# A change to a kernel

A Trainium2 kernel in raw Bass. Each change is traced through the code before it is run; then its result is given, and at the end why.

## The inputs

From the reference program:

~~~python
D_MODEL = 1024
BATCH = 1
SEQ = 512
DEPTH = 2
N_A_LAYERS = DEPTH // 2
N_B_LAYERS = DEPTH - N_A_LAYERS
D_FF = 4 * D_MODEL
NORM_EPS = 1e-6
CHUNK = 128
SGU_WIDTH = D_MODEL
SGU_GROUPS = 8
SGU_GROUP_DIM = SGU_WIDTH // SGU_GROUPS
N_HEADS = 16
N_KV_HEADS = 4
HEADS_PER_GROUP = N_HEADS // N_KV_HEADS
HEAD_DIM = D_MODEL // N_HEADS
CMP_BLOCK = 32
CMP_STRIDE = 16
CMP_HIDDEN = 4 * HEAD_DIM
SEL_BLOCK = 64
N_SELECT = 16
WINDOW = 512
Q_BLOCK = 16
N_BRANCH = 3
FORCE_SCORE = 1e4
DEPTH_2 = 1
D_MIX = D_MODEL
SB_HEADS = 8
SB_HEAD_DIM = 64
SB_WIDTH = SB_HEADS * SB_HEAD_DIM
DF_HEADS = 4
DF_HEAD_DIM = 64
DF_V_DIM = 2 * DF_HEAD_DIM
DF_QK_WIDTH = DF_HEADS * 2 * DF_HEAD_DIM
DF_WIDTH = DF_HEADS * DF_V_DIM
IN_COLS = 4 * SB_WIDTH + 2 * DF_QK_WIDTH + 2 * DF_WIDTH
BLOCK_Q = 128
EPS = 1e-6
_drawn_inputs = setup_inputs
def setup_inputs(seed=0):
    out = dict(first_inputs(seed))
    for name, value in second_inputs(seed + 1).items():
        if name != "x":
            out[name + "_2"] = value
    return out
def setup_inputs(seed=0):
    import zlib
    import numpy as np
    out = dict(_drawn_inputs(seed))
    spreads = {}
    factors = {'a_ln_b': 3.959,
     'cmp_b1': 6.476,
     'cmp_b2': 3.415,
     'norm_g_2': 8.0,
     'b_ada_2': 8.0,
     'q_norm_g_2': 8.0,
     'k_norm_g_2': 8.0,
     'lambda_q1_2': 4.761,
     'lambda_k1_2': 8.0,
     'lambda_q2_2': 64.0,
     'lambda_k2_2': 64.0,
     'subln_g_2': 36.606}
    for name, (base, spread) in spreads.items():
        noise = np.random.default_rng([zlib.crc32(name.encode()), seed]).standard_normal(out[name].shape)
        drawn = base * np.exp(spread * noise) if base else spread * noise
        out[name] = __import__('jax').numpy.asarray(drawn.astype(out[name].dtype))
    for name, factor in factors.items():
        out[name] = (out[name] * factor).astype(out[name].dtype)
    return out
~~~

## The kernel

This version passes the check below. Parts that the changes do not touch are left out, as marked.

~~~python
import math
import numpy as np
import concourse.bass as bass
from concourse import mybir
F32 = mybir.dt.float32
F32R = mybir.dt.float32r
BF16 = mybir.dt.bfloat16
ALU = mybir.AluOpType
ACT = mybir.ActivationFunctionType
AX_X = mybir.AxisListType.X
RADD = bass.bass_isa.ReduceOp.add
P = 128
T, D = 512, 1024
# ... lines 14 to 20 left out
HEADS, GROUPS, HD = 16, 4, 64
CMP, CMP_STRIDE, CMP_BLOCK = 31, 16, 32
LAM_INIT = 0.8 - 0.6 * math.exp(-0.3 * 0)
# ... lines 24 to 26 left out
Q_POS, Q_B2, Q_QG, Q_KG, Q_SUB, PAR2 = 0, 32, 33, 34, 35, 36
# ... lines 28 to 47 left out
SV_CHUNK, SG_CHUNK, DF_CHUNK, OUT_CHUNK = 48, 49, 50, 54
# ... lines 49 to 52 left out
def program(nc, x, c, ada_w, ada_b, norm_g, a_w_in, a_ln_g, a_ln_b, a_w_s, a_b_s, a_w_out, kv_ada_w,
# ... lines 54 to 57 left out
    def at(name, shape, dt, offset):
        return nc.alloc_sbuf_tensor_at(name, shape, dt, offset=offset)
# ... lines 60 to 63 left out
    X, _ = sb("X", [P, TT, D])
# ... lines 65 to 71 left out
    WH, o_w = sb("WH", [P, 4, 2048], F32R)
    MRAW, o_mraw = sb("MRAW", [P, 2, 4, 512])
    MACC, o_macc = sb("MACC", [P, 512])
    MROW, _ = sb("MROW", [P, 512])
    GB, _ = sb("GB", [P, 2, 512])
    GATE, o_gate = sb("GATE", [P, 3, D])
    RB, o_rb = sb("RB", [P, 2, 512])
    SQ, _ = sb("SQ", [P, 2, 512])
    sb("RK_END", [P, 32])
    IDENT, _ = sb("IDENT", [P, P])
    C1, _ = sb("C1", [P, PAR1])
    C02, _ = sb("C02", [P, P + PAR2])
    MCOL, _ = sb("MCOL", [P, P])
    AB, _ = sb("AB", [P, 2, 8])
    AB2, _ = sb("AB2", [P, 2, 8])
    SCT, _ = sb("SCT", [P, 2, 8])
    CS, _ = sb("CS", [P, 8])
    ST, _ = sb("ST", [P, 3, 8])
    EPST, _ = sb("EPST", [P, 1])
    GT, o_gt = sb("GT", [P, TT, GROUPS * 4 * 3])
    SM, _ = sb("SM", [P, 48])
    NS, _ = sb("NS", [P, 2, TT])
    ONES, _ = sb("ONES", [P, 1])
# ... lines 95 to 99 left out
    M3 = [at("M3a", [P, 4, 512], F32, o_w + 24576), at("M3b", [P, 4, 512], F32, o_y + 8192)]
# ... lines 101 to 114 left out
    VT = at("VT", [P, 2, TT, GROUPS * HD], F32, o_macc)
    RK = at("RK", [P, 2, 8, 130], F32, o_rb)
    CW1 = [at("CW1k", [P, 16, 256], F32, o_mraw), at("CW1v", [P, 16, 256], F32, o_hid)]
    w_at = [o_w]
    def scratch(name, shape, dt=F32):
        t = at(name, shape, dt, w_at[0])
        w_at[0] += -(-int(np.prod(shape[1:])) * 4 // 32) * 32
        assert w_at[0] <= o_w + 32768
# ... lines 123 to 126 left out
    W2K, W2V = scratch("W2K", [P, 2, 2, HD]), scratch("W2V", [P, 2, HD])
    B2V = scratch("B2V", [CMP, HD])
    KC = scratch("KC", [P, GROUPS, 2, 32], F32R)
    KCh, KCl = KC[:, :, 0, :], KC[:, :, 1, :]
    VC = scratch("VC", [P, GROUPS, 2 * HD])
    MD, IDB = scratch("MD", [P, P], BF16), scratch("IDB", [P, P], BF16)
    MCM = scratch("MCM", [P, TT, 32], BF16)
    assert w_at[0] <= o_w + 16384
    w_at[0] = o_w + 16384
# ... lines 136 to 139 left out
        ("SQT", o_hid), ("SKT", o_hid + 8192), ("SV", o_hid + 16384), ("SG", o_hid + 24576),
        ("DQ", o_y), ("DK", o_y + 8192), ("DG", o_mraw), ("DV", o_mraw + 8192))]
    SQT, SKT, SV, SG, DQ, DK, DG, DV = second
    SBH, SBL = at("SBH", [P, 4, T], F32R, o_hid), at("SBL", [P, 4, T], F32R, o_hid + 8192)
# ... lines 144 to 150 stand in the diff
    LOWER, LOWER_L = (at(n, [P, 768], dt, o_macc + 2048) for n, dt in (("LOWER", F32), ("LOWER_L", F32R)))
    LOWER_H = at("LOWER_H", [P, 640], F32R, o_macc + 5120)
    TRI, NON = (at(n, [P, P], F32R, o_rb + 2048 + 512 * i) for i, n in enumerate(("TRI", "NON")))
    MS, IDS = (at(n, [P, P], BF16, o_rb + 3072 + 256 * i) for i, n in enumerate(("MS", "IDS")))
# ... lines 155 to 165 left out
    def sem(name):
        return nc.alloc_semaphore(name)
    par1_in, par_in, ws_in, ln_in, bs_in = (sem(n) for n in ("par1_in", "par_in", "ws_in", "ln_in", "bs_in"))
    x_in = [sem(f"x_in{tt}") for tt in range(TT)]
    pool_c, ones_c = sem("pool_consts"), sem("ones")
    w_in = [sem(f"w_in{s}") for s in range(4)]
    w_hi, w_lo, w_used = sem("w_hi"), sem("w_lo"), sem("w_used")
    m_in = [sem("m_in0"), sem("m_in1")]
    m3_in, w_first, w_hi0 = [sem("m3_in0"), sem("m3_in1")], sem("w_first"), sem("w_hi_first_half")
    m_acc, m_red, m_c, m_post, gb_in = (sem(n) for n in ("m_acc", "m_red", "m_c", "m_post", "gb_in"))
    full, ev_a, ev_d = sem("full"), sem("ev_a"), sem("ev_d")
    tile_hi, tile_rdy = sem("tile_hi"), sem("tile_rdy")
    cols, act_c, coef = sem("cols"), sem("act_c"), sem("coef")
    n_sq, n_sd, n_rs, n_y, n_x, n_xn, n_full = (sem(n) for n in (
        "n_sq", "n_sd", "n_rs", "n_y", "n_x", "n_xn", "n_full"))
    coef0, x_raw, x_ev = sem("first_coefs"), sem("x_raw"), sem("x_scaled")
    mix_t, mix_w, mix_b, mix_e, mix_cr = (sem("mix_" + n) for n in (
        "turned", "weights", "bias", "bias_moved", "bias_ready"))
    relu_rdy, relu_sq = sem("relu_rdy"), sem("relu_sq")
    n_s1, n_bi, n_g1, n_ev, n_e2, t2_hi, t2_rdy = (sem(n) for n in (
        "n_first_sum", "n_first_bias", "n_first_gated", "n_turned", "n_turned2", "tile2_hi", "tile2_rdy"))
    ln_st, ln_sd, ln_v, mix_c = sem("ln_st"), sem("ln_sd"), sem("ln_v"), sem("mix_c")
    cw0_in, cw1_in = sem("cw0_in"), [sem("cw1_in0"), sem("cw1_in1")]
    cw_in, hc_f, hc_b, hc_r, kc_f, kc_r = (sem(n) for n in (
        "cw_in", "hc_full", "hc_bias", "hc_rdy", "kc_full", "kc_rdy"))
    k_hi, k_lo, kc_full32 = sem("k_hi"), sem("k_lo"), sem("kc_full32")
    vc_zero, vc_copies = sem("nsa_cmp_values_cleared"), sem("nsa_cmp_values_copied")
    a_sh, a_st, a_sc, a_mx, a_nm, a_ex, a_cs, a_rc = (sem("nsa_" + n) for n in (
# ... lines 194 to 201 stand in the diff
        "lam_in", "lam", "sq", "ss", "sd", "r", "n"))
    d_sl, d_sa, d_sb, d_sc, d_nm, d_ex, d_rc, d_nr, d_t, d_pt, d_pv, d_o = (sem("d_" + n) for n in (
        "slope", "staged_a", "staged_b", "scores", "negmax", "exp", "recip", "diff", "turned", "pt", "pv", "out"))
    d_sq, d_ss, d_sd, d_rs, d_on, d_ot, d_f = (sem("d_o_" + n) for n in (
        "sq", "ss", "sd", "rs", "on", "turned", "gated"))
    pool_passed, sync_passed = sem("pool_passed"), sem("sync_passed")
    out_rdy, out_done = sem("out_rdy"), sem("out_done")
    def cols_of(w, at_, n=512):
        return w.rearrange("(k p) n -> p k n", p=P)[:, :, bass.ds(at_, n)]
# ... lines 211 to 220 left out
    FF_MODS = (((), ((0, 0),), ((1, 0), (2, 0)), ((3, 0),), ((0, 1),), ((1, 1),), ((2, 1), (4, 0)), ((3, 1), (0, 2)),
                ((1, 2),), ((2, 2),), ((4, 1), (3, 2)), ((0, 3), (1, 3)), ((2, 3),), ((3, 3),), (), ()),
               ((), ((0, 0),), ((1, 0),), (), ((0, 1),), (), ((1, 1),), (), ((0, 2),), (), ((0, 3),), (), (), (), (), ()))
# ... lines 224 to 229 stand in the diff
        n = Count()
        def half_weight(w, col, u):
            src = w.rearrange("(k p) n -> p k n", p=P)[:, bass.ds(4 * (u % 2), 4), bass.ds(col, 512)]
# ... lines 233 to 246 left out
        def mod(which, chunk, gate=None):
# ... lines 248 to 267 left out
        def rows(dst, at_, src):
            k = src.shape[0]
            sp.dma_start(dst[at_:at_ + k, :], src).then_inc(par1_in if dst is PR1 else par_in, 16)
# ... lines 271 to 285 left out
        for half in range(2):
            s = slice(HD * half, HD * half + HD)
# ... lines 288 to 290 left out
        rows(PR2, Q_SUB, subln_g_2)
# ... lines 292 to 361 left out
        sp.dma_start(B2V[:], cmp_b2[1:2, :].to_broadcast([CMP, HD])).then_inc(cw_in, 16)
# ... lines 363 to 370 left out
        for i, v in enumerate((lambda_q1_2, lambda_q2_2, lambda_k1_2, lambda_k2_2)):
            sp.dma_start(LAM[:, i, :], v.to_broadcast([P, HD])).then_inc(lam_in, 16)
# ... lines 373 to 382 left out
    def pool_program(pool):
# ... lines 384 to 404 left out
        pool.tensor_tensor(flat(MIXC[:]), flat(MIXC[:]), flat(BS[:]), ALU.add).then_inc(mix_cr, 1)
# ... lines 406 to 425 left out
        def stage_hi(pair, e):
            s, q = slice(HD * e, HD * e + HD), 2 * (pair % 2) + e
# ... lines 428 to 431 left out
        def stage_lo(pair, e):
            s, o, q = slice(HD * e, HD * e + HD), slice(HD * (1 - e), HD * (1 - e) + HD), 2 * (pair % 2) + e
            pool.wait_ge(a_sh, 2 * pair + 2)
            pool.tensor_tensor(QS[o, q, :], QT[s, pair, :], QS[s, q, :].bitcast(F32), ALU.subtract).then_inc(a_st, 1)
            pool.wait_ge(a_st, 2 * pair + e + 1)
        def weights(u):
# ... lines 438 to 440 left out
            for at_, br_ in parts(u):
                w, c_ = PB[row(u) % 12][:, at_:at_ + L], 12 + 12 * (S % 2) + 6 * blk + 3 * e + 1 + br_
                pool.tensor_scalar(w, w, SM[:, c_:c_ + 1], None, ALU.mult).then_inc(a_ps, 1)
# ... lines 444 to 451 left out
        pool.tensor_copy(VC[32:64, :, HD:2 * HD], VC[0:32, :, 0:HD]).then_inc(vc_copies, 1)
        pool.wait_ge(vc_copies, 1)
        for S in range(SUPER):
# ... lines 455 to 487 left out
        pool.tensor_copy(MB[:], MBF[:]).then_inc(pool_c, 1)
        pool.memset(BONE[:], 0.0).then_inc(pool_c, 1)
        pool.wait_ge(pool_c, 26)
# ... lines 491 to 496 stand in the diff
            s = slice(HD * e, HD * e + HD)
            o = slice(HD * (1 - e), HD * (1 - e) + HD)
            if h >= 2:
                pool.wait_ge(z_z, 2 * h - 2)
            pool.tensor_copy(ZK[o, 0, :], SKT[s, j, :]).then_inc(z_sk, 1)
# ... lines 502 to 507 stand in the diff
                s, c_ = slice(HD * e, HD * e + HD), slice(256 * half, 256 * half + 256)
                pool.tensor_copy(FQ[s, e, c_], DQ[s, head, c_]).then_inc(staged, 1)
                pool.wait_ge(staged, 3 * head + 1 + e)
            pool.tensor_scalar(SID[:, half, :], IDENT[:], SLP[:, head:head + 1], None, ALU.mult
                               ).then_inc(staged, 1)
            pool.wait_ge(staged, 3 * head + 3)
        pool.wait_ge(z_r, 3 * SB_HEADS)
        pool.memset(FQ[:], 0.0).then_inc(pool_c, 1)
        pool.wait_ge(pool_c, 29)
# ... lines 517 to 522 stand in the diff
                pool.wait_ge(d_sc, 8 * h - 4 + 4 * half)
                stage_df(half, h)
    SUPER, PER = 2 * KT, 7
    UNITS = PER * SUPER
    TURN_LAG, COPY_LAG, VALUES_LAG = 12, 14, 16
    def unit(u):
        S, i = u // PER, u % PER
# ... lines 530 to 536 left out
        S, i, pair, qts, blk, br, e, L = unit(u)
        return ((0, 0), (L, 1)) if br is None else ((0, br),)
    def wide(u):
        S, i, pair, qts, blk, br, e, L = unit(u)
# ... lines 541 to 548 left out
        S, i = u // PER, u % PER
# ... lines 550 to 562 left out
    SB_BANK, SB_COL, SB_AT = (0, 1, 0, 2), (0, 0, P, 0), (0, 512, P, 768)
    SB_PART = ((0, 768, 0), (768, 1280, 1024))
# ... lines 565 to 567 left out
    def act_program(act):
# ... lines 569 to 593 left out
        def scaled(k, src, done):
            if k >= 2:
                act.wait_ge(tile_rdy, k - 1)
            act.activation(RB[:, k % 2, :], src, ACT.Identity, scale=AB[:, 0, k:k + 1],
# ... lines 598 to 742 left out
        def ff(second):
            def relu2(first_k):
                def evict(b, ps):
# ... lines 746 to 749 left out
                    act.activation(RB[:, k % 2, :], ps, ACT.Relu).then_inc(relu_rdy, 1)
                    act.wait_ge(relu_rdy, r + 1)
                    act.activation(HIDh[:, k, :], RB[:, k % 2, :], ACT.Square).then_inc(tile_hi, 1)
# ... lines 753 to 801 left out
        for j in range(2):
            for mo in range(2):
                act.wait_ge(hc_b, 4 * j + 2 * mo + 2)
                act.activation(HC[:, mo, :].rearrange("p (g c) -> p g c", c=CMP),
                               hidden(j, mo)[:, 1:129].rearrange("p (g c) -> p g c", c=32)[:, :, 0:CMP],
                               ACT.Gelu_apprx_tanh, bias=SM[:, 40 + 2 * j + mo:41 + 2 * j + mo]).then_inc(hc_r, 1)
            if j == 0:
                act.wait_ge(kc_f, 1)
                act.wait_ge(pool_c, 8)
                act.activation(KCF[:, :, 0:CMP], PS[:, 3, 0:GROUPS * CMP].rearrange("p (g c) -> p g c", c=CMP),
                               ACT.Identity,
                               bias=C02[:, P + Q_B2:P + Q_B2 + 1]).then_inc(kc_full32, 1)
        def exp(u):
            S, i, pair, qts, blk, br, e, L = unit(u)
            act.wait_ge(a_nm, u + 1)
            if i == 0:
                act.activation(PBC[S % 2][:], PBC[S % 2][:], ACT.Exp, scale=-1.0).then_inc(a_ex, 1)
# ... lines 819 to 822 left out
            for j, (at_, br_) in enumerate(parts(u)):
                c_ = 2 * (u % 4) + j
                a = act.activation(w[:, at_:at_ + L], PS[:, u % 3, at_:at_ + L], ACT.Exp, bias=SM[:, c_:c_ + 1],
                                   accum_out=SM[:, sums + br_:sums + br_ + 1])
            a.then_inc(a_ex, 1)
        def copy(u):
# ... lines 829 to 831 left out
            p = P if u % PER else HD
# ... lines 833 to 841 left out
        for t in range(UNITS + VALUES_LAG + 1):
# ... lines 843 to 846 left out
            S, at_ = (t - VALUES_LAG - PER) // PER, (t - VALUES_LAG) % PER
            if at_ == 0 and 0 <= S < SUPER:
# ... lines 849 to 860 left out
        def hi_two(u):
            if u % 2 == 0:
                act.wait_ge(w_used, u // 2)
            else:
                act.wait_ge(full, 4 * CHUNK_GROUP[(u - 3) // 2] + 4)
            hi(u)
        hi_two(2 * SG_CHUNK)
        chunk(to(lambda b: SV[:, b, :]), split=False)
        hi_two(2 * SG_CHUNK + 1)
        def sb_exp(h, part):
            f, t, _ = SB_PART[part]
            act.wait_ge(z_az, 2 * h + part + 1)
            act.activation(AZ[h % 2][:, f:t], AZ[h % 2][:, f:t], ACT.Exp).then_inc(z_e, 1)
        def sb_log(h, part):
            f, t, _ = SB_PART[part]
            act.wait_ge(z_e, 2 * h + part + 1)
            act.activation(AZ[h % 2][:, f:t], AZ[h % 2][:, f:t], ACT.Ln, bias=1.0).then_inc(z_l, 1)
        def sb_weights(h, i):
            b, f, t = ((1, 512, 768), (0, 0, 512), (2, 768, 1280))[i]
            act.wait_ge(z_r, 3 * h + i + 1)
            act.activation(AZ[h % 2][:, f:t], PS[:, 3 * (h % 2) + b, 0:t - f], ACT.Exp).then_inc(z_a, 1)
        def softplus_hi(h, part):
            f, t, _ = SB_PART[part]
            act.wait_ge(z_sp, 2 * h + part + 1)
            act.activation(SPH[h % 2][:, f:t], AZ[h % 2][:, f:t], ACT.Copy).then_inc(z_sh, 1)
        def lower_hi(h):
            act.wait_ge(z_c, 3 * h + 3)
            act.activation(LOWER_H[:], LOWER[:, 0:640], ACT.Copy).then_inc(z_ch, 1)
# ... lines 889 to 906 left out
                act.activation(DV[:, b, :], PS[:, 7, :], ACT.Copy).then_inc(ev_a, 1)
        def norm_root(i):
            act.wait_ge(dn_ss, i + 1)
# ... lines 910 to 917 stand in the diff
        for part in range(2):
            softplus_hi(0, part)
        gate_raw(1)
        lower_hi(0)
# ... lines 922 to 924 left out
        hi_two(2 * DF_CHUNK)
        gate_unit(3)
        hi_two(2 * DF_CHUNK + 1)
        n.group += 1
        for h in range(SB_HEADS):
            for i in range(3):
                sb_weights(h, i)
            if h < SB_HEADS - 1:
# ... lines 933 to 937 left out
            if h < SB_HEADS - 1:
                for part in range(2):
                    softplus_hi(h + 1, part)
            if h < SB_HEADS - 1:
                lower_hi(h + 1)
            for i in ((h,), (6, 7), ())[max(h - 5, 0)]:
                norm_root(i)
# ... lines 945 to 954 stand in the diff
        def df_exps(n_):
            for u in (2 * n_, 2 * n_ + 1):
                d = u % 6
# ... lines 958 to 961 left out
                act.activation(DB[d][:, 0:L], PS[:, u % 4, 0:L], ACT.Exp, bias=SM[:, u % 4:u % 4 + 1],
                               accum_out=SM[:, 4 + u % 4:5 + u % 4]).then_inc(d_ex, 1)
# ... lines 964 to 970 left out
        df_exps(1)
        for n_ in range(DF_STEPS + 1):
            if n_ + 2 < DF_STEPS:
# ... lines 974 to 979 stand in the diff
        act.wait_ge(d_ss, 4)
        act.activation(SM[:, 24:40], SM[:, 8:24], ACT.Sqrt, scale=1.0 / P, bias=EPST[:]).then_inc(d_sd, 1)
        for h in range(DF_HEADS):
# ... lines 983 to 987 left out
    def evict_raw(copy, done, b, ps):
        j = b // 2
        for e in range(2):
            h = 2 * (b % 2) + e
            two = ps[HD * e:HD * e + HD, :].rearrange("p (c m o) -> p o m c", m=8, o=2)
            for odd in range(2):
                last = copy(RK[HD * odd:HD * odd + HD, j, :, 1 + 32 * h:33 + 32 * h], two[:, odd])
# ... lines 995 to 997 left out
    PSF = PS[:].rearrange("p b n -> p (b n)")
    def column_of(m, count=1):
        at_ = 4 * (m == 8)
        return bank({6: 6, 7: 8, 8: 8, 9: 10}[m], 3)[:, at_:at_ + 4 * count]
    def dve_program(dve):
# ... lines 1003 to 1006 left out
        def lo(u, at_=None):
            dve.wait_ge(w_hi, at_ or u + 1)
            dve.tensor_tensor(WL[:, u % 4, 0:width(u)], RAW[:, u % 4, 0:width(u)],
                              WH[:, wslot(u), 0:width(u)].bitcast(F32), ALU.subtract).then_inc(w_lo, 1)
        def lo_half(u, i):
            s = slice(1024 * i, 1024 * i + 1024)
            dve.wait_ge(*((w_hi0, 1) if u == i == 0 else (w_hi, u + 1)))
            last = dve.tensor_tensor(WL[:, u % 4, s], RAW[:, u % 4, s], WH[:, u % 4, s].bitcast(F32), ALU.subtract)
# ... lines 1015 to 1017 left out
        def split_next():
            lo(2 * n.chunk + 2)
            lo(2 * n.chunk + 3)
        def mod_acc(vec, acc=MACC[:], after=None, part=range(KT), raw=None, m=None):
# ... lines 1022 to 1026 left out
            for k in part:
# ... lines 1028 to 1032 left out
                if k == 0:
                    dve.tensor_scalar(acc, src, vec[:, 0:1], None, ALU.mult).then_inc(m_acc, 1)
                else:
                    dve.wait_ge(m_acc, 8 * m + k)
                    dve.scalar_tensor_tensor(out=acc, in0=src, scalar=vec[:, k:k + 1], in1=acc,
                                             op0=ALU.mult, op1=ALU.add).then_inc(m_acc, 1)
        def mod_post(dst, gate=False):
            m = n.mod
            dve.wait_ge(m_red, m + 1)
            if gate:
                dve.wait_ge(gb_in, 32 * (n.gate + 1))
                dve.tensor_tensor(GB[:, 0, :], GB[:, 0, :], MROW[:], ALU.add).then_inc(m_c, 1)
# ... lines 1045 to 1047 left out
                else:
                    dve.tensor_tensor(dst, GB[:, 0, :], GB[:, 1, :], ALU.mult).then_inc(m_post, 1)
                n.gate += 1
            else:
                v = MROW[:].rearrange("p (a b) -> p a b", a=4)
                t = GB[:, 0, :].rearrange("p (a b) -> p a b", a=4)
                dve.tensor_tensor(t, v, IDENT[:, None, :].to_broadcast([P, 4, P]), ALU.mult).then_inc(m_c, 1)
                dve.wait_ge(m_c, m + 1)
                dve.tensor_reduce(dst, t, AX_X, ALU.add).then_inc(m_post, 1)
# ... lines 1057 to 1089 left out
        def head():
            def normed(tt):
# ... lines 1092 to 1094 left out
                dve.tensor_scalar(V[:, tt, :], X[:, tt, :], ST[:, 2, tt:tt + 1], None, ALU.mult).then_inc(n_xn, 1)
# ... lines 1096 to 1106 left out
            dve.tensor_copy(C02[:], PS[:, 5, 0:P + PAR2]).then_inc(ev_d, 1)
# ... lines 1108 to 1116 left out
            coefs(0, AB, 8, 0, C_NG, slice(0, 4)).then_inc(coef0, 1)
# ... lines 1118 to 1134 left out
            coefs(0, AB, 8, 0, C_NG, slice(4, 8)).then_inc(coef0, 1)
# ... lines 1136 to 1140 left out
        def norm(row, sets, from_psum, mods=()):
# ... lines 1142 to 1146 left out
            else:
                for tt in range(TT):
                    y = Y[:, tt, 0:512]
                    dve.wait_ge(n_s1, gated[0] + tt + 1)
                    dve.tensor_tensor(y, y, GATE[:, row, 0:512], ALU.mult).then_inc(n_g1, 1)
# ... lines 1152 to 1157 left out
            def add(tt):
                y = Y[:, tt, 512:1024]
                if not from_psum:
                    dve.wait_ge(full, 4 * tail + tt + 1)
                    dve.tensor_tensor(y, y, bank(tail, tt), ALU.add).then_inc(ev_d, 1)
            def gate_(tt):
                y = Y[:, tt, 512:1024]
                if from_psum:
                    dve.wait_ge(ev_a, freed(tail)[0] + tt + 1)
                    dve.tensor_tensor(y, bank(tail, tt), GATE[:, row, 512:1024], ALU.mult).then_inc(ev_d, 1)
                else:
                    dve.wait_ge(n_sq, sq[0] + 1)
                    dve.tensor_tensor(y, y, GATE[:, row, 512:1024], ALU.mult).then_inc(n_y, 1)
            def update(tt):
# ... lines 1172 to 1179 left out
                dve.scalar_tensor_tensor(out=X[:, tt, :], in0=Y[:, tt, :], scalar=ST[:, 2, tt:tt + 1],
                                         in1=X[:, tt, :], op0=ALU.mult, op1=ALU.add).then_inc(n_x, 1)
# ... lines 1182 to 1231 left out
        def split(src, dh, dl):
# ... lines 1233 to 1235 left out
            dve.tensor_tensor(dl, src, dh.bitcast(F32), ALU.subtract).then_inc(tile_rdy, 1)
# ... lines 1237 to 1243 left out
        def v_stats(i):
            def evict(b, ps):
                dve.wait_ge(ev_a, freed(n.group)[0] + b + 1)
                dve.bn_stats(LNS[:, b, i, :], V[:, b, 512 * i:512 * i + 512]).then_inc(ln_st, 1)
                if i == 1:
                    dve.wait_ge(ln_st, TT + 2 * b + 1)
                    dve.bn_aggr(SM[:, 2 * b:2 * b + 2], LNS[:, b].rearrange("p a b -> p (a b)")).then_inc(ln_st, 1)
# ... lines 1251 to 1260 left out
        for tt in range(TT):
            dve.tensor_scalar(V[:, tt, :], V[:, tt, :], SM[:, 2 * tt:2 * tt + 1], ST[:, 2, tt:tt + 1],
                              ALU.subtract, ALU.mult).then_inc(ln_v, 1)
        def mixed(k):
# ... lines 1265 to 1267 left out
            dve.scalar_tensor_tensor(out=s.rearrange("p (c t) -> p c t", c=TT),
# ... lines 1269 to 1271 left out
                                     op1=ALU.add).then_inc(mix_c, 1)
            dve.wait_ge(mix_c, 2 * k + 1)
            dve.wait_ge(ev_a, freed(g)[0] - 3 + k % 4)
            dve.tensor_tensor(UT[:, k, :], s, UT[:, k, :], ALU.mult).then_inc(mix_c, 1)
# ... lines 1276 to 1309 left out
        def mixer_out(row, sets, columns=False):
            def gated_half(b, ps):
                dve.wait_ge(m_post, n.mod)
                dve.wait_ge(ev_a, freed(n.group)[0] + b + 1)
                dve.tensor_tensor(Y[:, b, 0:512], ps, GATE[:, row, 0:512], ALU.mult).then_inc(ev_d, 1)
# ... lines 1315 to 1322 left out
        def ff(layer, sets):
            def relu2(first_k):
                def evict(b, ps):
# ... lines 1326 to 1329 left out
                    dve.scalar_tensor_tensor(out=SQ[:, k % 2, :], in0=RB[:, k % 2, :], scalar=1.0,
                                             in1=RB[:, k % 2, :], op0=ALU.mult, op1=ALU.mult).then_inc(relu_sq, 1)
                    dve.wait_ge(relu_sq, relus[0])
                    dve.wait_ge(tile_hi, his[0])
                    dve.tensor_tensor(HIDl[:, k, :], SQ[:, k % 2, :], HIDh[:, k, :].bitcast(F32),
                                      ALU.subtract).then_inc(tile_rdy, 1)
                    dve.sem_inc(ev_d, 1)
                return evict
            def add_y(q, i):
                def evict(b, ps):
# ... lines 1340 to 1343 left out
                    else:
                        dve.tensor_tensor(y, y, ps, ALU.add).then_inc(ev_d, 1)
# ... lines 1346 to 1384 left out
        def kv_br(br):
            def evict(b, ps):
                i = 2 * br + b
                if b < 2:
                    dve.wait_ge(k_hi, i + 1)
                    for e in range(2):
                        s, h = slice(HD * e, HD * e + HD), 2 * b + e
                        dve.tensor_tensor(KDl[s, br, h, :], ps[s, :], KDh[s, br, h, :].bitcast(F32),
                                          ALU.subtract).then_inc(k_lo, 1)
# ... lines 1394 to 1401 left out
        def hidden_bias(j, mo):
# ... lines 1403 to 1405 left out
            dve.tensor_tensor(b, ps[:, 0:1], C1[:, C_B1 + i:C_B1 + i + 1], ALU.add).then_inc(hc_b, 1)
            dve.wait_ge(hc_b, 2 * i + 1)
            dve.tensor_tensor(b, ps[:, 128:129], b, ALU.add).then_inc(hc_b, 1)
# ... lines 1409 to 1414 left out
        dve.tensor_tensor(KCl[:], KCF[:], KCh[:].bitcast(F32), ALU.subtract).then_inc(kc_r, 1)
        hidden_bias(1, 1)
        def compressed_values():
# ... lines 1418 to 1420 left out
            dve.tensor_tensor(VC[0:CMP, :, 0:HD], PS[0:CMP, 4, 0:GROUPS * HD].rearrange("p (g d) -> p g d", g=GROUPS),
                              B2V[:, None, :].to_broadcast([CMP, GROUPS, HD]), ALU.add).then_inc(kc_r, 1)
        def four(t):
            return t.rearrange("p (r c) -> p r c", r=4)
        def negmax(u):
            S, i, pair, qts, blk, br, e, L = unit(u)
            dve.wait_ge(a_sc, u + 1)
            if i == 0:
# ... lines 1429 to 1432 left out
                dve.tensor_reduce(w, two.rearrange("p r k c -> p r c k"), AX_X, ALU.add).then_inc(a_mx, 1)
                dve.wait_ge(a_mx, 2 * S + 1)
                dve.tensor_reduce(SM[:, 8:12], w, AX_X, ALU.max).then_inc(a_mx, 1)
                dve.wait_ge(a_mx, 2 * S + 2)
                dve.scalar_tensor_tensor(out=w, in0=SM[:, 8:12, None].to_broadcast([P, 4, 32]), scalar=FLOOR, in1=w,
                                         op0=ALU.max, op1=ALU.subtract).then_inc(a_nm, 1)
                return
            c_ = 2 * (u % 4)
            if br is None:
                m, v = SM[:, c_:c_ + 2], PS[:, u % 3, 0:2 * L].rearrange("p (h c) -> p h c", h=2)
            else:
                m, v = SM[:, c_:c_ + 1], PS[:, u % 3, 0:L]
# ... lines 1445 to 1450 left out
        def sums_of(S):
            return SM[:, 12 + 12 * (S % 2):24 + 12 * (S % 2)]
        def cmp_col(S):
            return sums_of(S).rearrange("p (r b) -> p r b", b=3)[:, :, 0:1]
        def cmp_sums(S):
            dve.wait_ge(a_ex, PER * S + 1)
            dve.tensor_reduce(cmp_col(S), four(PBC[S % 2][:]), AX_X, ALU.add).then_inc(a_cs, 1)
        def coefs_of(S):
# ... lines 1459 to 1466 left out
            dve.tensor_tensor(s_, GT[:, a:b + 1:b - a, 3 * head:3 * head + 6], s_, ALU.mult).then_inc(a_rc, 1)
        def weights(u):
            S, i, pair, qts, blk, br, e, L = unit(u)
            if i == 0:
                dve.wait_ge(a_rc, 3 * S + 3)
                dve.tensor_tensor(four(PBC[S % 2][:]), four(PBC[S % 2][:]), cmp_col(S).to_broadcast([P, 4, 32]),
                                  ALU.mult).then_inc(a_pc, 1)
                return
            w, c_ = weights_of(u)[:, 0:L], 6 * blk + 3 * e + 1 + br
            dve.tensor_scalar(w, w, sums_of(S)[:, c_:c_ + 1], None, ALU.mult).then_inc(a_pd, 1)
# ... lines 1477 to 1479 left out
        def out_lo(S):
            dve.wait_ge(a_oh, S + 1)
            dve.tensor_tensor(both(HIDl, S), PS[:, 6 + S % 2, 0:2 * P].rearrange("p (t c) -> p t c", c=P),
                              both(HIDh, S).bitcast(F32), ALU.subtract).then_inc(a_ol, 1)
        for t in range(UNITS + VALUES_LAG + 2):
# ... lines 1485 to 1493 left out
            S, at_ = (t - 8) // PER, (t - 8) % PER
            if 0 <= S < SUPER:
                if at_ == 0:
                    coefs_of(S)
                    weights(PER * S)
                elif at_ in (1, 4):
                    weights(PER * S + 3 * (at_ // 4 + 1))
# ... lines 1501 to 1503 left out
            if t == UNITS + 7:
                lo(2 * n.chunk)
# ... lines 1506 to 1509 left out
        lo(2 * n.chunk + 1)
# ... lines 1511 to 1514 left out
        lo(2 * SG_CHUNK)
        lo(2 * SG_CHUNK + 1)
        dve.tensor_scalar(SM[:, 40:41], C02[:, P + Q_QG:P + Q_QG + 1], 0.125, None, ALU.mult).then_inc(lam_c, 1)
        dve.wait_ge(lam_in, 64)
# ... lines 1519 to 1538 stand in the diff
            if h >= 1:
                dve.wait_ge(z_r, 3 * h)
            dve.tensor_copy(LOWER[:].rearrange("p (a b) -> p a b", a=2)[:, :, 0:P], sp[:, P:7 * P].rearrange("p (a b) -> p a b", a=2)[:, :, 0:P]
                            ).then_inc(z_c, 1)
            dve.tensor_tensor(LOWER[:, 512:640], sp[:, 640:768], sp[:, 0:P], ALU.add).then_inc(z_c, 1)
            dve.wait_ge(z_c, 3 * h + 2)
            dve.tensor_tensor(LOWER[:, P:384], sp[:, 256:512], LOWER[:, 384:640], ALU.add).then_inc(z_c, 1)
        def softplus_lo(h, part):
            f, t, _ = SB_PART[part]
            e = h % 2
            dve.wait_ge(z_sh, 2 * h + part + 1)
            if part == 0:
                dve.wait_ge(z_c, 3 * h + 3)
            dve.tensor_tensor(SPL[e][:, f:t], AZ[e][:, f:t], SPH[e][:, f:t].bitcast(F32), ALU.subtract
                              ).then_inc(z_sl, 1)
        def lower_lo(h):
            dve.wait_ge(z_ch, h + 1)
            dve.tensor_tensor(LOWER_L[:, 0:640], LOWER[:, 0:640], LOWER_H[:].bitcast(F32), ALU.subtract).then_inc(z_cl, 1)
        def sb_gate(h):
            e, j = h % 2, h // 2
            s = slice(HD * e, HD * e + HD)
            dve.wait_ge(z_pv, h + 1)
            if h >= 2:
                dve.wait_ge(z_ol, h - 1)
            ends = lambda t: t.rearrange("p (t c) -> p t c", c=P)[:, 0:TT:3, :]
# ... lines 1564 to 1576 stand in the diff
            dve.wait_ge(dn_sd, i + 1)
            dve.reciprocal(DSQ[i][:], DSQ[i][:]).then_inc(dn_r, 1)
            dve.wait_ge(dn_r, i + 1)
            dve.scalar_tensor_tensor(out=t, in0=t, scalar=gain, in1=DSQ[i][:], op0=ALU.mult, op1=ALU.mult
                                     ).then_inc(dn_n, 1)
        dve.wait_ge(pool_c, 28)
        for h in range(2):
            for part in range(2):
                minus_abs(h, part)
        for part in range(2):
            softplus(0, part)
        lower_sums(0)
# ... lines 1589 to 1603 stand in the diff
            if h < SB_HEADS - 1:
                softplus(h + 1, 1)
# ... lines 1606 to 1621 stand in the diff
        for _ in range(4):
            dve.sem_inc(tile_rdy, 1)
        n.group, n.chunk = 67, OUT_CHUNK
        def negmaxes(n_):
            for u in (2 * n_, 2 * n_ + 1):
                dve.wait_ge(d_sc, u + 1)
                dve.tensor_reduce(SM[:, u % 4:u % 4 + 1], PS[:, u % 4, 0:P * (n_ % TT + 1)], AX_X, ALU.max,
                                  negate=True).then_inc(d_nm, 1)
        def difference(n_):
# ... lines 1631 to 1635 left out
            dve.reciprocal(SM[:, r:r + 2], SM[:, a:a + 2]).then_inc(d_rc, 1)
            dve.wait_ge(d_rc, 2 * n_ + 1)
            dve.scalar_tensor_tensor(out=SM[:, 30 + n_ % 2:31 + n_ % 2], in0=SM[:, a:a + 1], scalar=SM[:, 41:42],
                                     in1=SM[:, r + 1:r + 2], op0=ALU.mult, op1=ALU.mult).then_inc(d_rc, 1)
            dve.wait_ge(d_rc, 2 * n_ + 2)
            dve.scalar_tensor_tensor(out=first[:, 0:L], in0=other[:, 0:L], scalar=SM[:, 30 + n_ % 2:31 + n_ % 2],
                                     in1=first[:, 0:L], op0=ALU.mult, op1=ALU.add).then_inc(d_nr, 1)
        def scaled_out(n_):
            i, r = n_ % TT, 8 + 2 * (n_ % 4)
# ... lines 1645 to 1658 stand in the diff
        for h in range(DF_HEADS):
            dve.wait_ge(d_sq, h + 1)
            dve.tensor_reduce(SM[:, 8 + 4 * h:12 + 4 * h], DB[h][:].rearrange("p (q d) -> p q d", q=TT), AX_X,
                              ALU.add).then_inc(d_ss, 1)
        dve.wait_ge(d_sd, 1)
        dve.reciprocal(SM[:, 8:24], SM[:, 24:40]).then_inc(d_rs, 1)
        dve.wait_ge(d_rs, 1)
        for h in range(DF_HEADS):
            t = DO[:, h, :].rearrange("p (q d) -> p q d", q=TT)
            dve.tensor_tensor(t, t, SM[:, 8 + 4 * h:12 + 4 * h][:, :, None].to_broadcast([P, TT, P]), ALU.mult
                              ).then_inc(d_on, 1)
        for h in range(DF_HEADS):
# ... lines 1671 to 1673 left out
            dve.scalar_tensor_tensor(out=DF[:, h % 2, :], in0=PS[:, h, :], scalar=SM[:, 43:44],
                                     in1=DG[:, h, :], op0=ALU.mult, op1=ALU.mult).then_inc(d_f, 1)
            his[0] += 1
            dve.wait_ge(tile_hi, his[0])
            dve.tensor_tensor(HTl[:, h + 4, :], DF[:, h % 2, :], HTh[:, h + 4, :].bitcast(F32), ALU.subtract
                              ).then_inc(tile_rdy, 1)
        n.tile += 8
        def add_out(i):
            def evict(b, ps):
                y, r, c_ = Y[:, b, 512 * i:512 * i + 512], X[:, b, 512 * i:512 * i + 512], slice(512 * i, 512 * i + 512)
                dve.wait_ge(full, 4 * n.group + b + 1)
                dve.tensor_tensor(y, ps, GATE[:, G_2, c_], ALU.mult).then_inc(ev_d, 1)
                dve.wait_ge(ev_d, freed(n.group)[1] + b + 1)
                dve.tensor_tensor(r, r, y, ALU.add).then_inc(out_rdy, 1)
# ... lines 1688 to 1690 left out
    def pe_program(pe):
# ... lines 1692 to 1709 left out
        def three(po, k, s, kind, th, tl, u, c_=slice(0, 512)):
# ... lines 1711 to 1915 left out
        for c_ in range(2):
# ... lines 1917 to 2106 left out
        def make_z(h):
            e, j = h % 2, h // 2
            own, other = slice(HD * e, HD * e + HD), slice(HD * (1 - e), HD * (1 - e) + HD)
            pe.wait_ge(z_sk, 2 * h + 2)
# ... lines 2111 to 2121 left out
            for b in (1, 2):
                pe.matmul(PS[:, 3 * e + b, 0:P], IDS[:], MS[:], start=False, stop=False, skip_group_check=True
                          ).then_inc(z_z, 1)
        def minus_sums(h):
            e = h % 2
            hi, lo = SPH[e], SPL[e]
            def add(m, b, c_, n_, src, at_):
                return pe.matmul(PS[:, 3 * e + b, c_:c_ + n_], m[:], src[:, at_:at_ + n_], start=False, stop=True,
                                 skip_group_check=True)
            pe.wait_ge(z_sl, 2 * h + 1)
# ... lines 2132 to 2137 left out
            pe.wait_ge(z_cl, h + 1)
# ... lines 2139 to 2141 left out
            pe.wait_ge(z_sl, 2 * h + 2)
# ... lines 2143 to 2147 left out
        def sb_values(h):
            a, bank_ = AZ[h % 2], 3 * (h % 2) + 1
            def outer(st, qt, start=False):
                at_ = SB_AT[3 - st] + P * (qt - st)
                return pe.matmul(PS[0:HD, bank_, P * qt:P * qt + P], SV[:, st, HD * h:HD * h + HD], a[:, at_:at_ + P],
                                 start=start, stop=False, skip_group_check=True)
            def inner(st, start=False):
                qt = max(st, 1)
                at_, n_ = SB_AT[3 - st] + P * (qt - st), P * (3 - qt)
# ... lines 2157 to 2178 left out
        for h in range(SB_HEADS):
# ... lines 2180 to 2191 left out
            if h < SB_HEADS - 2:
                pe.wait_ge(z_f, 2 * h + 2)
# ... lines 2194 to 2227 left out
        pe.wait_ge(z_f, 2 * SB_HEADS - 2)
# ... lines 2229 to 2231 left out
        pe.wait_ge(z_f, 2 * SB_HEADS)
        for n_ in range(DF_STEPS + 2):
# ... lines 2234 to 2284 left out
~~~

## The check

Each version is built for the chip and then run in the instruction-level simulator with its race detector on. The run must end, and the outputs must be finite and agree with the reference within bounds. A version can fail by a data race, a semaphore race, a deadlock, NaN or inf, wrong values, a read of memory that it has not written, or a refusal by the build. The simulator fills memory that was never written with NaN and refuses most reads of bytes that still belong to an earlier tile.

## Change 1, to the kernel above

~~~diff
--- before.py
+++ after.py
@@ -144,7 +144,6 @@
     DSQ = [at(f"DSQ{i}", [P, T], F32, o_mraw + 2048 * i if i < 7 else o_macc) for i in range(8)]
     LAM = at("LAM", [P, 4, HD], F32, o_macc)
     SLP = at("SLP", [P, 8], F32, o_gt)
-    SP_ = [at(f"SP{e}", [P, 1280], F32, o_w + 16384 + 5120 * e) for e in range(2)]
     AZ = [at("AZ0", [P, 1280], F32, o_w + 26624), at("AZ1", [P, 1280], F32, o_gate + 7168)]
     SPH = [at(f"SPH{e}", [P, 1280], F32R, o_w + 16384 + 5120 * e) for e in range(2)]
     SPL = [at("SPL0", [P, 1280], F32R, o_w + 26624), at("SPL1", [P, 1280], F32R, o_gate + 7168)]
@@ -194,8 +193,8 @@
         "staged_hi", "staged", "scores", "max", "negmax", "exp", "cmp_sums", "coef"))
     a_pc, a_pd, a_ps, a_t, a_pta, a_ptd, a_pv, a_oh, a_ol = (sem("nsa_" + n) for n in (
         "cmp_weights", "weights_dve", "weights_pool", "turned", "pt_act", "pt_dve", "pv", "out_hi", "out_lo"))
-    z_sk, z_z, z_rl, z_az, z_e, z_l, z_sp, z_sh, z_sl, z_c, z_ch, z_cl = (sem("sb_" + n) for n in (
-        "keys_staged", "z", "relu", "abs", "e", "log", "softplus", "softplus_hi", "softplus_lo", "lower", "lower_hi",
+    z_sk, z_z, z_az, z_e, z_l, z_sp, z_sh, z_sl, z_c, z_ch, z_cl = (sem("sb_" + n) for n in (
+        "keys_staged", "z", "abs", "e", "log", "softplus", "softplus_hi", "softplus_lo", "lower", "lower_hi",
         "lower_lo"))
     z_r, z_a, z_pv, z_f, z_oh, z_ol = (sem("sb_" + n) for n in ("rem", "a", "pv", "gated", "out_hi", "out_lo"))
     lam_in, lam_c, dn_sq, dn_ss, dn_sd, dn_r, dn_n = (sem("df_" + n) for n in (
@@ -224,6 +223,7 @@
     IN2 = (0, 1, 2, 3, 4, 5, 7, 6)
     SB_HEADS = 8
     DF_STEPS = DF_HEADS * TT
+    NORMED_LATE = {2: (0, 1), 4: (2, 3), 5: (4,), 6: (5,)}
     def norm_bank(i):
         return 6 if i < 7 else 0
     def sync_program(sp):
@@ -491,6 +491,13 @@
         for e in range(2):
             s = slice(HD * e, HD * e + HD)
             pool.memset(BONE[s, s], 1.0 / HD).then_inc(pool_c, 1)
+        def sb_split(h):
+            s, j = slice(HD * (h % 2), HD * (h % 2) + HD), h // 2
+            pool.wait_ge(z_f, 2 * h + 2)
+            pool.tensor_copy(SBH[s, j, :], RB[s, 0, :]).then_inc(z_oh, 1)
+            pool.wait_ge(z_oh, h + 1)
+            pool.tensor_tensor(SBL[s, j, :], RB[s, 0, :], SBH[s, j, :].bitcast(F32), ALU.subtract).then_inc(z_ol, 1)
+            pool.wait_ge(z_ol, h + 1)
         pool.wait_ge(ev_a, freed(61)[0])
         for h in range(SB_HEADS):
             e, j = h % 2, h // 2
@@ -502,6 +509,9 @@
             pool.wait_ge(z_sk, 2 * h + 1)
             pool.tensor_copy(ZK[o, 1, :], SQT[s, j, :]).then_inc(z_sk, 1)
             pool.wait_ge(z_sk, 2 * h + 2)
+            if h >= 2:
+                sb_split(h - 2)
+        sb_split(SB_HEADS - 2)
         def stage_df(half, head):
             staged = (d_sa, d_sb)[half]
             for e in range(2):
@@ -517,6 +527,7 @@
         pool.wait_ge(dn_n, 1)
         stage_df(0, 0)
         stage_df(1, 0)
+        sb_split(SB_HEADS - 1)
         pool.wait_ge(dn_n, 4)
         for h in range(1, DF_HEADS):
             for half in range(2):
@@ -910,8 +921,6 @@
             act.activation(DSQ[i][:], PS[:, norm_bank(i), :], ACT.Sqrt, bias=EPST[:]).then_inc(dn_sd, 1)
         for part in range(2):
             sb_exp(0, part)
-        act.wait_ge(lam_c, 3)
-        act.activation(SM[:, 34:36], SM[:, 32:34], ACT.Exp).then_inc(lam_c, 1)
         gate_raw(0)
         for part in range(2):
             sb_log(0, part)
@@ -945,10 +954,13 @@
             if h == SB_HEADS - 1:
                 act.wait_ge(ev_a, freed(n.group)[0] + 12)
                 act.activation(DG[:], DG[:], ACT.Silu)
-            if h % 2:
+            if h % 2 and h < SB_HEADS - 1:
                 hi_two(2 * DF_CHUNK + h + 1)
+            if h == SB_HEADS - 1:
+                act.wait_ge(lam_c, 3)
+                act.activation(SM[:, 34:36], SM[:, 32:34], ACT.Exp).then_inc(lam_c, 1)
             df_unit(2 * h + 1)
-            if h % 2:
+            if h % 2 and h < SB_HEADS - 1:
                 hi_two(2 * DF_CHUNK + h + 2)
         n.group, n.chunk = 67, OUT_CHUNK
         act.wait_ge(z_pv, SB_HEADS)
@@ -974,6 +986,8 @@
                 df_exps(n_ + 2)
             if n_ >= 1:
                 df_copy(n_ - 1)
+            if n_ in (4, 8):
+                hi_two(2 * OUT_CHUNK + n_ // 8)
         act.wait_ge(d_o, DF_STEPS)
         for h in range(DF_HEADS):
             act.activation(DB[h][:], DO[:, h, :], ACT.Square).then_inc(d_sq, 1)
@@ -1519,20 +1533,19 @@
         dve.tensor_tensor(LAM[:, 0:2, :], LAM[:, 0:2, :], LAM[:, 2:4, :], ALU.mult).then_inc(lam_c, 1)
         dve.wait_ge(lam_c, 2)
         dve.tensor_reduce(SM[:, 32:34], LAM[:, 0:2, :], AX_X, ALU.add).then_inc(lam_c, 1)
+        def z_of(h, part):
+            f, t, c_ = SB_PART[part]
+            return PSF[:, 1536 * (h % 2) + c_:1536 * (h % 2) + c_ + t - f]
         def minus_abs(h, part):
             f, t, c_ = SB_PART[part]
-            e, at_ = h % 2, 2 * h + part + 1
-            z = PSF[:, 1536 * e + c_:1536 * e + c_ + t - f]
-            dve.wait_ge(z_z, at_)
-            dve.tensor_scalar(SP_[e][:, f:t], z, 0.0, None, ALU.max).then_inc(z_rl, 1)
-            dve.wait_ge(z_rl, at_)
-            dve.scalar_tensor_tensor(out=AZ[e][:, f:t], in0=SP_[e][:, f:t], scalar=-2.0, in1=z,
-                                     op0=ALU.mult, op1=ALU.add).then_inc(z_az, 1)
+            dve.wait_ge(z_z, 2 * h + part + 1)
+            dve.tensor_scalar(AZ[h % 2][:, f:t].bitcast(mybir.dt.int32), z_of(h, part).bitcast(mybir.dt.int32), -2147483648, None, ALU.bitwise_or).then_inc(z_az, 1)
         def softplus(h, part):
             f, t, _ = SB_PART[part]
             e = h % 2
             dve.wait_ge(z_l, 2 * h + part + 1)
-            dve.tensor_tensor(AZ[e][:, f:t], SP_[e][:, f:t], AZ[e][:, f:t], ALU.add).then_inc(z_sp, 1)
+            dve.scalar_tensor_tensor(out=AZ[e][:, f:t], in0=z_of(h, part), scalar=0.0, in1=AZ[e][:, f:t],
+                                     op0=ALU.max, op1=ALU.add).then_inc(z_sp, 1)
         def lower_sums(h):
             sp = AZ[h % 2]
             dve.wait_ge(z_sp, 2 * h + 1)
@@ -1564,13 +1577,6 @@
             out_ = PS[:, 3 * e + 1, :]
             dve.tensor_tensor(ends(RB[s, 0, :]), ends(out_[0:HD, :]), ends(SG[s, j, :]), ALU.mult).then_inc(z_f, 1)
             dve.tensor_tensor(RB[s, 0, P:384], out_[HD:P, P:384], SG[s, j, P:384], ALU.mult).then_inc(z_f, 1)
-        def sb_split(h):
-            s, j = slice(HD * (h % 2), HD * (h % 2) + HD), h // 2
-            dve.wait_ge(z_f, 2 * h + 2)
-            dve.tensor_copy(SBH[s, j, :], RB[s, 0, :]).then_inc(z_oh, 1)
-            dve.wait_ge(z_oh, h + 1)
-            dve.tensor_tensor(SBL[s, j, :], RB[s, 0, :], SBH[s, j, :].bitcast(F32), ALU.subtract
-                              ).then_inc(z_ol, 1)
         def normed_tile(i):
             t = (DQ, DK)[i // 4][:, i % 4, :]
             gain = (SM[:, 40:41], C02[:, P + Q_KG:P + Q_KG + 1])[i // 4]
@@ -1589,15 +1595,11 @@
         for part in range(2):
             softplus_lo(0, part)
         lower_lo(0)
-        dve.wait_ge(lam_c, 4)
-        dve.tensor_tensor(SM[:, 42:43], SM[:, 35:36], SM[:, 34:35], ALU.subtract).then_inc(lam_c, 1)
-        dve.tensor_scalar(SM[:, 43:44], C02[:, P + Q_SUB:P + Q_SUB + 1], 1.0 - LAM_INIT, None, ALU.mult
-                          ).then_inc(lam_c, 1)
-        dve.wait_ge(lam_c, 6)
-        dve.tensor_scalar(SM[:, 41:42], SM[:, 42:43], -LAM_INIT, None, ALU.add).then_inc(lam_c, 1)
         for i in range(2):
             lo(2 * DF_CHUNK + i)
         for h in range(SB_HEADS):
+            for i in (6, 7) if h == SB_HEADS - 1 else ():
+                normed_tile(i)
             if h < SB_HEADS - 1:
                 softplus(h + 1, 0)
             sb_gate(h)
@@ -1606,16 +1608,17 @@
                 lower_sums(h + 1)
                 for part in range(2):
                     softplus_lo(h + 1, part)
-            sb_split(h)
             if h < SB_HEADS - 1:
                 lower_lo(h + 1)
+            if h % 2 and h < SB_HEADS - 1:
+                lo(2 * DF_CHUNK + h + 1)
             if h < SB_HEADS - 2:
-                for part in range(2):
-                    minus_abs(h + 2, part)
-            if h % 2:
-                for i in range(1, 3):
-                    if h + i < SB_HEADS + 1:
-                        lo(2 * DF_CHUNK + h + i)
+                minus_abs(h + 2, 0)
+                if h % 2:
+                    lo(2 * DF_CHUNK + h + 2)
+                minus_abs(h + 2, 1)
+            for i in NORMED_LATE.get(h, ()):
+                normed_tile(i)
             for i in ((h,), (6, 7), ())[max(h - 5, 0)]:
                 normed_tile(i)
         dve.wait_ge(z_ol, SB_HEADS)
@@ -1645,14 +1648,22 @@
             dve.wait_ge(d_pv, n_ + 1)
             dve.tensor_scalar(DO[:, n_ // TT, P * i:P * i + P], PS[:, 6 + n_ % 2, 0:P], SM[:, r:r + 1], None, ALU.mult
                               ).then_inc(d_o, 1)
-        dve.wait_ge(lam_c, 7)
         negmaxes(0)
         negmaxes(1)
+        dve.wait_ge(lam_c, 4)
+        dve.tensor_tensor(SM[:, 42:43], SM[:, 35:36], SM[:, 34:35], ALU.subtract).then_inc(lam_c, 1)
+        dve.tensor_scalar(SM[:, 43:44], C02[:, P + Q_SUB:P + Q_SUB + 1], 1.0 - LAM_INIT, None, ALU.mult
+                          ).then_inc(lam_c, 1)
+        dve.wait_ge(lam_c, 6)
+        dve.tensor_scalar(SM[:, 41:42], SM[:, 42:43], -LAM_INIT, None, ALU.add).then_inc(lam_c, 1)
+        dve.wait_ge(lam_c, 7)
         for n_ in range(DF_STEPS + 3):
             if n_ < DF_STEPS:
                 difference(n_)
             if n_ + 2 < DF_STEPS:
                 negmaxes(n_ + 2)
+            if n_ == 5:
+                lo(2 * OUT_CHUNK)
             if n_ >= 3:
                 scaled_out(n_ - 3)
         lo(2 * n.chunk + 1)
~~~

### Trace

1. Hunks in order.
- SP_ removed (the pair sharing bytes with SPH at o_w + 16384). Semaphore z_rl removed.
- NORMED_LATE = {2: (0, 1), 4: (2, 3), 5: (4,), 6: (5,)} added.
- Pool gains sb_split: RB, SBH, SBL, with z_f, z_oh, z_ol.
- Activation: the lambda Exp moves from the start of the block to head 7. The hi_two calls of head 7 move to steps 4 and 8 of the differential loop.
- Vector: minus_abs becomes one bitwise or from PSUM. softplus reads z from PSUM. sb_split leaves. The lambda arithmetic moves. normed_tile(6), normed_tile(7) are added at the head of trip 7. The lo calls and minus_abs are reordered. A NORMED_LATE loop is inserted before the loop `for i in ((h,), (6, 7), ())[max(h - 5, 0)]:`. lo(2 * OUT_CHUNK) is placed at n_ == 5.

2. SP_ and z_rl. Is any user left? The printed users were minus_abs and softplus, both rewritten. The name list loses "relu" together with z_rl, giving 11 targets: z_sk, z_z, z_az, z_e, z_l, z_sp, z_sh, z_sl, z_c, z_ch, z_cl. The strings are keys_staged, z, abs, e, log, softplus, softplus_hi, softplus_lo, lower, lower_hi, lower_lo: also 11. The unpacking works.

3. The bitwise or. Input is PSUM fp32 viewed as int32, output is SBUF fp32 viewed as int32, and the immediate is -2147483648. The Trainium skill (DVE scalar operands, raw-bit mode) states that or is exact on the 32-bit lane and that an immediate there is a raw pattern. Setting the sign bit gives -|z|, the value that z - 2*max(z, 0) gave. One PSUM input, 4-byte elements: legal. softplus then gives max(z, 0) + log(1 + exp(-|z|)), the intended value, again with a single PSUM input.

4. Does the later z read meet the matrix engine's adds into the same banks? minus_sums(h) begins with `pe.wait_ge(z_sl, 2 * h + 1)`. That increment comes from softplus_lo(h, 0), which waits for z_c 3h+3, reached only after lower_sums(h). Both softplus parts of h are issued before lower_sums(h). For h=0, `for part in range(2): softplus(0, part)` stands before lower_sums(0); for h+1 softplus(h + 1, 1) stands before lower_sums(h + 1). In-order Vector execution puts the PSUM reads earlier than the z_sl increment, so this closes.

5. Pool split. For h=2, Pool stages head 2, then sb_split(0) waits for z_f 2 and brings z_ol to 1. sb_gate(2) waits for z_ol 1, which matches. Middle: sb_gate(5) waits for z_ol 4, which sb_split(3) gives in Pool trip 5; that trip needs z_z 8, head 3's z. Last: sb_gate(7) waits for z_ol 6, given by sb_split(5) in Pool trip 7. sb_split(6) follows the loop and needs z_f 14; sb_split(7) needs z_f 16. The final Vector wait for z_ol 8 is fed by all eight. No cycle appears. RB, SBH and SBL are SBUF, legal for Pool. SBH[s, j] covers SQT[s, j], whose staging for head h preceded its z product, hence z_f. The next staging touches another slice.

6. Lambda. The chain lam_c 3 (Vector), 4 (Activation at head 7), 6, 7 is intact. Activation reaches the Exp without needing the later Vector lines. Vector waits for 4 only after negmaxes(0) and negmaxes(1), and SM[:, 41:42] is first used by difference(0), after the wait for 7. Columns 32 to 35 have no other printed writer between the start of this chain and the final Sqrt.

7. Weights. Old head 7 did hi 108 and 109 and lo 108. The new code does hi 108 at n_=4, hi 109 at n_=8 and lo(108) at n_=5, with OUT_CHUNK=54. For odd h below 7 the pairs are lo 102/103, 104/105, 106/107. Activation at n_=4 needs negmaxes(6), issued in Vector trip 4, before lo(108) in trip 5. No cycle in the printed lines.

8. The normed tiles, run by hand. Is each tile normalised once? The old loop is still a context line after the new one:
- h=0: old gives tile 0. h=1: old gives tile 1.
- h=2: NORMED_LATE gives 0, 1; old gives 2.
- h=3: old gives 3. h=4: NORMED_LATE gives 2, 3; old gives 4.
- h=5: NORMED_LATE gives 4; old gives 5. h=6: NORMED_LATE gives 5; old gives 6, 7.
- h=7: the new head-of-trip loop gives 6, 7; old gives ().
Every tile is handled twice, 16 calls for 8 tiles.

9. Consequence for semaphores. normed_tile(i) issues `dve.reciprocal(DSQ[i][:], DSQ[i][:]).then_inc(dn_r, 1)`, then `dve.wait_ge(dn_r, i + 1)`, then the multiply reading DSQ[i]. In trips 0 and 1 dn_r goes to 1, 2 and each wait is exact. In trip 2, call 0 aims at 3 but waits for 1, already met: the multiply on DSQ[0] is not held for the reciprocal just issued. Call 1 aims at 4 and waits for 2. Call 2 aims at 5 and waits for 3, reached by an older reciprocal. No later call is exact either: the last has dn_r going to 16 against a wait for 8. The wait that exists to order the read after write on DSQ is void from trip 2 on.

10. Does in-order Vector issue cover it? The Trainium skill (VectorE) says the DRAIN does not make a same-engine read-after-write safe and asks for a semaphore. Nothing separates the reciprocal from its reader except the stale wait. This is an unordered pair on DSQ[0], [P, 512], whatever the engines' timing.

11. Values. The second pass inverts DSQ back to the root and multiplies again: t becomes t * gain / sd, then times gain * sd, so t * gain². The normalisation is lost for queries and keys. With q_norm_g_2 and k_norm_g_2 enlarged by 8, the scores are badly wrong too.

12. Readers of dn_n, such as `pool.wait_ge(dn_n, 4)`, now count duplicate calls: dn_n 4 can arrive in trip 2 from the second pass over tile 1, before tile 3 has been done. Pool's own path is held by z_f 14 and 16, so DQ is settled for it. The matrix engine's waits are left out. No wait becomes unreachable, since the counts only rise faster, so a hang is not expected.

13. Weighing. The arithmetic change, the Pool split and the moved weights hold. The duplicated normed_tile calls give both a missing order on DSQ, from head 2 on, and wrong q and k values at the end. The unordered reciprocal and multiply are met while the kernel runs, before any output is compared, so a data race is forecast. Wrong values are the alternative if the detector lets same-engine pairs go.

Verdict before the run: it fails with a data race (chance of passing: 3 in 100).

### Result

The version failed with a data race.

~~~text
RaceCondition: Single-core race (core 0)
READ(DSQ0_147) without proper synchronization with prior op WRITE(DSQ0_147) which is DVE instruction #1373, but this READ is only synchronized with DVE instructions through #1367.
Prior Instruction I-6421 : DVE Reciprocal wait:S[df_sd]>=1 out=[dt.float32@DSQ0_147_set:[[512, 128], [1, 512]]] in=[dt.float32@DSQ0_147_set:[[512, 128], [1, 512]]]  update:S[df_r]++1
Current Instruction I-6423 : DVE TensorScalarPtr wait:S[df_r]>=1 out=[dt.float32@DQ_141_set:[[2048, 128], [1, 512]]] in=[dt.float32@DQ_141_set:[[2048, 128], [1, 512]], dt.float32@SM_77_set+40:[[48, 128], [1, 1]], dt.float32@DSQ0_147_set:[[512, 128], [1, 512]]] op0=AluOpType.mult reverse0=False op1=AluOpType.mult reverse1=False apply_transpose=False is_tensor_scalar_addr=False is_scalar_tensor_tensor=True is_tensor_tensor_scan=False negate_second_output=False  update:S[df_n]++1
~~~

## Trying a fix

Steps 8 to 10 found this fault. The message's DVE Reciprocal I-6421 on DSQ0 and its reader I-6423, waiting for only df_r 1, are the second normed_tile(0), in trip 2. The retained old loop must go, leaving NORMED_LATE and the trip 7 loop as the sole callers.

~~~diff
--- before.py
+++ after.py
@@ -1620,6 +1620,4 @@
             for i in NORMED_LATE.get(h, ()):
                 normed_tile(i)
-            for i in ((h,), (6, 7), ())[max(h - 5, 0)]:
-                normed_tile(i)
         dve.wait_ge(z_ol, SB_HEADS)
         for _ in range(4):
~~~

The calls become 0, 1 in trip 2, 2, 3 in trip 4, 4 in trip 5, 5 in trip 6, and 6, 7 in trip 7. Each tile is normalised once, in order, so dn_r reaches exactly i + 1 and dn_n ends at 8. The Activation's norm_root calls come early enough. The remaining risk is a left-out dn_n wait that guards the DG and DV writes over DSQ bytes: it may need a tile sooner and deadlock. Chance of passing: 84 in 100.

The patched version passed the check.

The run confirms that with `NORMED_LATE` and the trip 7 loop as the callers the check finds no race, deadlock or wrong value; the patched version was not run on a chip. The patch cures the fault, adds no order and keeps the late schedule. The forecast's `dn_n` wait guarding `DG` and `DV` was a guess at left-out lines; no deadlock came. The printed code shows no other place to mend: Activation's like loop calls `norm_root` once per tile.

## Why change 1 failed

The deciding rule is in the message, and the Trainium skill's VectorE page agrees: the DRAIN does not make a same-engine read after write safe. Before the change one loop normalised each tile once and in order, so the wait for `i + 1` named its own reciprocal's increment.

A chip is harmed. Even when ordered, a second reciprocal and multiply is applied to tile 0, which is wrong arithmetic (not run). Whether the multiply would also read stale values is not shown: the page measured a `[P,1]` scalar operand and a copy of a tile's tail, while this multiply reads the whole tile from its first column.

The trace in hindsight. The forecast was right. Steps 8 and 9 decided it, with 16 calls for 8 tiles and a wait for 1 where the call aims at 3. Step 11's t * gain² assumes that `DSQ` still holds the first reciprocal; `DSQ[0]` to `DSQ[3]` share bytes with `DG`, whose writers are largely left out, so that exact value is unshown and not run. Step 12 left the matrix engine's waits open. The patched version has neither step 11's double normalisation nor step 12's early `dn_n` count. Its pass also bears out, for the check, the bitwise or, the Pool split, the moved lambda chain and the moved weights of steps 3 to 7, though no run tested any of them alone.

To carry over. When calls that wait on a counting semaphore are rescheduled into a new loop, list every call per trip, old loop included, and check that the count each wait names cannot be reached before the increment of the instruction whose result it is meant to guard.
